# A change to a kernel

A Trainium2 kernel in raw Bass. Each change is traced through the code before it is run; then its result is given, and at the end why.

## The inputs

From the reference program:

~~~python
D_MODEL = 1024
BATCH = 1
SEQ = 256
DEPTH = 2
GRID_W = 64
CTX_LEN = 256
EPS = 1e-6
F32 = jnp.float32
SSD_HEADS = 8
SSD_HEAD_DIM = 64
SSD_INNER = SSD_HEADS * SSD_HEAD_DIM
SSD_GROUPS = 2
SSD_STATE = 128
SSD_CHUNK = 128
SSD_CONV = 3
SSD_GN = SSD_GROUPS * SSD_STATE
SSD_XB = SSD_INNER + SSD_GN
SSD_CONV_DIM = SSD_XB + SSD_GN
ATTN_HEADS = 8
ATTN_KV_HEADS = 2
ATTN_HEAD_DIM = 64
ATTN_Q_PER_KV = ATTN_HEADS // ATTN_KV_HEADS
ATTN_INNER = ATTN_HEADS * ATTN_HEAD_DIM
ATTN_KV_INNER = ATTN_KV_HEADS * ATTN_HEAD_DIM
ATTN_BLOCK = 128
ATTN_SCALE = ATTN_HEAD_DIM ** -0.5
ROPE_THETA = 10000.0
ROPE_AXIS_DIM = ATTN_HEAD_DIM // 2
HY_WIDTH = 512
HY_CONV = 3
HY_BANDS = 16
HY_EMB = 1 + 2 * HY_BANDS
HY_HIDDEN = 64
HY_FAST_DECAY_PCT = 0.3
HY_SLOW_DECAY_PCT = 1.5
HY_TARGET = 1e-2
D_MIX = SSD_INNER + ATTN_INNER + HY_WIDTH
D_FF = ((8 * D_MODEL // 3 + 255) // 256) * 256
N_MOD = 6
OFF_K = 0
OFF_V = OFF_K + ATTN_KV_INNER
OFF_XB = OFF_V + ATTN_KV_INNER
~~~

The reference program's inputs, by name, type and shape:

~~~text
x: float32 [1, 256, 1024]
c: float32 [1, 1024]
ctx: float32 [1, 256, 1024]
c_ctx: float32 [1024]
w_mod: float32 [2, 1024, 6144]
b_mod: float32 [2, 6144]
norm1_g: float32 [2, 1024]
w_in: float32 [2, 1024, 3856]
ssd_conv_w: float32 [2, 3, 1024]
ssd_conv_b: float32 [2, 1024]
ssd_a_log: float32 [2, 2, 8]
ssd_dt_bias: float32 [2, 2, 8]
ssd_d: float32 [2, 8]
ssd_norm_g: float32 [2, 512]
q_norm_g: float32 [2, 64]
k_norm_g: float32 [2, 64]
attn_norm_g: float32 [2, 512]
hy_conv_w: float32 [2, 3, 1536]
hy_conv_b: float32 [2, 1536]
hy_w1: float32 [2, 33, 64]
hy_b1: float32 [2, 64]
hy_freq: float32 [2, 64]
hy_w2: float32 [2, 64, 64]
hy_b2: float32 [2, 64]
hy_w3: float32 [2, 64, 1024]
hy_bias: float32 [2, 512]
hy_norm_g: float32 [2, 512]
w_out: float32 [2, 1536, 1024]
norm2_g: float32 [2, 1024]
w_gu: float32 [2, 1024, 5632]
w_down: float32 [2, 2816, 1024]
final_g: float32 [1024]
~~~

## The kernel

This version passes the check below. Parts that the changes do not touch are left out, as marked.

~~~python
import numpy as np
import concourse.bass as bass
from concourse import mybir
from contextlib import ExitStack
F32 = mybir.dt.float32
F32R = mybir.dt.float32r
ACT = mybir.ActivationFunctionType
ALU = mybir.AluOpType
AX_X = mybir.AxisListType.X
P = 128
D = 1024
L = 256
T = 2 * L
DEPTH = 2
KD = D // P
EPS = 1e-6
HEADS, HD = 8, 64
QKW = (HEADS + 2) * HD
GN = 256
NFREQ = 4
DFF = 2816
MODB = 6 * KD
CW = 256
OFF_K, OFF_XB, OFF_DT, OFF_C, OFF_Q, OFF_Z, OFF_HY = 0, 256, 1024, 1040, 1296, 1808, 2320
V_BMOD, V_N1, V_N2, V_SSDG, V_ATTG, V_HYG, V_SCB, V_HCB, V_FIN = 0, 48, 56, 64, 68, 72, 76, 84, 96
NA = 104
V_SCW, V_HCW, V_C, V_CC = NA, NA + 24, NA + 60, NA + 68
NB = 76
NV = NA + NB
W_IN = ([("xbc", OFF_XB + CW * i, i) for i in range(3)] + [("xbc", OFF_C, 3)]
# ... lines 31 to 33 left out
FFN = [(0, 6), (6, 5)]
STAGES = [("in", 15, 15), ("out", 8, 4), ("gu0", 12, 12), ("down0", 8, 4), ("gu1", 10, 10), ("down1", 8, 4)]
def plan():
    at, g, q = {}, 0, 0
    for l in range(DEPTH):
        for name, chunks, pairs in STAGES:
            at[l, name] = (g, q)
            g, q = g + chunks, q + pairs
    return at
PLAN = plan()
LAST_CHUNK = PLAN[DEPTH - 1, "down1"][0] + 7
HALF = 4 * CW
SMALL_LOADS = 18
CONV_CHUNKS = sum(kind in ("xbc", "hy") for kind, _, _ in W_IN)
CONV_BANK = (5, 6, 7, 0)
MODS = DEPTH * MODB // 2
MODS_BEFORE, MODS_IN, MODS_SSD, MODS_ATT = 9, 11, 8, 8
PV_BEFORE = (0, 8 * T // P)
def ffn_at(l, part):
    return l * sum(n for _, n in FFN) + sum(n for _, n in FFN[:part])
def constants():
# ... lines 55 to 80 left out
    row, col = np.repeat(np.arange(L // 64), 64).astype(f4), np.tile(np.arange(64), L // 64).astype(f4)
# ... lines 82 to 86 left out
def backbone(nc, x, c, ctx_in, c_ctx, w_mod, b_mod, norm1_g, w_in, ssd_conv_w, ssd_conv_b, ssd_a_log,
# ... lines 88 to 90 left out
    with ExitStack() as stack:
        base = (nc.sbuf_base + 63) // 64 * 64
        KB = 1024
        def at(name, kb, shape, dt=F32):
            return nc.alloc_sbuf_tensor_at(name, [P] + shape, dt, offset=base + int(kb * KB))
        def sem(name):
            return stack.enter_context(nc.semaphore(name))
        xT = at("xT", 0, [KD, T])
# ... lines 99 to 109 left out
        c_sq = at("c_sq", 184, [6, P])
        c_fwd = at("c_fwd", 187, [2, 6 * P])
        c_inv = at("c_inv", 193, [NFREQ, L])
        c_rope = at("c_rope", 197, [2, 2, HD])
        vecT = at("vecT", 198, [DEPTH, NV])
        modv = at("modv", 199.5, [DEPTH, MODB, 2])
        amod = at("amod", 200.25, [DEPTH, 2, KD, 2])
        qkg = at("qkg", 200.5, [DEPTH, 2, HD])
# ... lines 118 to 120 left out
        bc16 = at("bc16", 203, [DEPTH, 3, 16])
        cact = at("cact", 203.5, [KD, 2])
        hyc = at("hyc", 203.625, [4])
        (dtr, dab, dmx, dt, adt, cs, ncs, tot, wst, ecs, etot) = (
            at(n, 203.75 + 0.25 * i, [4, 16]) for i, n in enumerate(
                ("dtr", "dab", "dmx", "dt", "adt", "cs", "ncs", "tot", "wst", "ecs", "etot")))
# ... lines 127 to 130 left out
        t_w3, t_decay, t_hyb = at("t_w3", 168, [D]), at("t_decay", 172, [2, 512]), at("t_hyb", 176, [512])
        t_w1, t_w2, t_feats = at("t_w1", 182, [HD]), at("t_w2", 182.25, [HD]), at("t_feats", 182.5, [L])
        t_arg, t_k, t_h = at("t_arg", 64, [L]), at("t_k", 65, [L]), at("t_h", 66, [2, L])
        t_filt = at("t_filt", 68, [2, D])
        t_mod = at("t_mod", 84, [4, 512])
        t_sum, t_diff = at("t_sum", 76, [2, 512]), at("t_diff", 80, [2, 512])
# ... lines 137 to 140 left out
        stag = at("stag", 32, [DEPTH, 2, P])
# ... lines 142 to 153 left out
        em = at("em", 40, [4, T])
# ... lines 155 to 165 left out
        ps = stack.enter_context(nc.psum_tensor("ps", [P, 8, 512], F32))
        MOD, STAT = 4, 5
        ident, ones, trif, trib = (c_sq[:, i, :] for i in range(4))
# ... lines 169 to 173 left out
        m_full = [sem("m_full0"), sem("m_full1")]
        mod_done = sem("mod_done")
# ... lines 176 to 181 left out
        S = {name: sem(name) for name in (
# ... lines 183 to 194 left out
        class Program:
            def __init__(self, eng, me):
                self.eng, self.me = eng, me
                self.made, self.seen, self.points = {}, {}, 0
            def sig(self, ins, name):
                self.made[name] = self.made.get(name, 0) + 1
                ins.then_inc(S[name], 1)
            def after(self, name, k=1):
                if k == 0:
                    return
                self.seen[name] = self.seen.get(name, 0) + k
                self.eng.wait_ge(S[name], self.seen[name])
            def own(self, name):
                self.eng.wait_ge(S[name], self.made[name])
            def link(self, ins):
                self.sig(ins, f"{self.me}_link")
            def settle(self):
                self.own(f"{self.me}_link")
            def chain(self, ins):
                self.link(ins)
                self.settle()
            def barrier(self):
                self.points += 1
                self.eng.drain().then_inc(reached[self.me], 1)
                for e in ("pe", "act", "dve"):
                    if e != self.me:
                        self.eng.wait_ge(reached[e], self.points)
        def tokens(l):
            return T if l == 0 else L
        def tile_orders(d):
            return (2, 3, 0, 1) if d == 0 else (3, 2, 1, 0)
        updates = [(d, s, tile_orders(d)[s], tile_orders(d)[s + 1]) for d in range(2) for s in range(3)]
        def per_head(src, t, d):
            return src[:, t, 8 * d:8 * d + 8].unsqueeze(2).to_broadcast([P, 8, HD])
        def heads(ap):
            return ap.rearrange("p (h d) -> p h d", d=HD)
        block = stack.enter_context(nc.Block())
        @block.sync
        def _(sp):
            sp.dma_start(x_nat[:, 0:2, :], x[0].rearrange("(t p) d -> p t d", p=P)).then_inc(x_full, 16)
            sp.dma_start(x_nat[:, 2:4, :], ctx_in[0].rearrange("(t p) d -> p t d", p=P)).then_inc(x_full, 16)
            for dst, src in ((c_sq, k_sq), (c_fwd, k_fwd), (c_inv, k_inv), (c_rope, k_rope)):
                sp.dma_start(dst[:], src).then_inc(consts_full, 16)
            def load_mod(m, i=0):
                if m >= 2:
                    sp.wait_ge(mod_done, i * 2 + (m - 1))
                src = w_mod[m // 24].rearrange("(k p) n -> p k n", p=P)
                sp.dma_start(m_raw[:, m % 2, :].rearrange("p (k n) -> p k n", n=CW),
                             src[:, :, bass.ds(i * (2 * CW) + (m % 24) * CW, CW)]).then_inc(m_full[m % 2], 16)
            def load_w(g, src, nk, step=0):
                if g >= 2:
                    sp.wait_ge(w_lo_pool, step + (g - 1))
                    sp.wait_ge(w_lo_dve, step + (g - 1))
                sp.dma_start(w_raw[:, g % 2, 0:nk * CW].rearrange("p (k n) -> p k n", n=CW), src)\
                    .then_inc(w_full[g % 2], 16)
            def load_small(l):
                for dst, src in ((t_w1[0:33, :], hy_w1[l]), (t_w2[0:64, :], hy_w2[l]), (t_w3[0:64, :], hy_w3[l]),
                                 (hyc[0:64, 0:1], hy_b1[l].rearrange("(p o) -> p o", o=1)),
                                 (hyc[0:64, 1:2], hy_freq[l].rearrange("(p o) -> p o", o=1)),
                                 (hyc[0:64, 2:3], hy_b2[l].rearrange("(p o) -> p o", o=1)),
                                 (t_hyb[0:1, :], hy_bias[l].rearrange("(o n) -> o n", o=1)),
                                 (t_feats[0:33, :], k_feats), (t_decay[:], k_decay)):
                    sp.dma_start(dst, src).then_inc(hyw_full, 16)
                sp.dma_start(wdt[:], w_in[l].rearrange("(k p) n -> p k n", p=P)[:, :, OFF_DT:OFF_DT + 16])\
                    .then_inc(wdt_full, 16)
            def load_in(l, j):
                load_w(PLAN[l, "in"][0] + j, w_in[l].rearrange("(k p) n -> p k n", p=P)[:, :, W_IN[j][1]:W_IN[j][1] + CW], 8)
# ... lines 262 to 306 left out
            def split(g, step=0):
                pool.wait_ge(w_hi_done, step * 2 + (2 * g + 1))
                nc.gpsimd.tensor_tensor(w_lo[:, g % 2, 0:HALF], w_raw[:, g % 2, 0:HALF],
                                        w_hi[:, g % 2, 0:HALF].bitcast(F32), ALU.subtract).then_inc(w_lo_pool, 1)
# ... lines 311 to 324 left out
        def _(pe):
# ... lines 326 to 328 left out
            def mod_step(m, step, i=0):
                j, k = step // KD, step % KD
                if step == 0:
                    pe.wait_ge(m_full[m % 2], i * 16 + 16 * (m // 2 + 1))
                last = mm(ps[:, MOD, bass.ds(i * 8 + (4 * m + 2 * j), 2)], m_raw[:, m % 2, k * CW + j * P:k * CW + (j + 1) * P],
                          cact[:, k, :], start=(k == 0), stop=(k == KD - 1))
                if step == 2 * KD - 1:
                    last.then_inc(mod_done, 1)
            def mods(first, chunks):
                for m in range(first, first + chunks):
                    for step in range(2 * KD):
                        mod_step(m, step)
            def row_step(m, k0, count):
                if k0 == 0:
                    pe.wait_ge(m_full[m % 2], 16 * (m // 2 + 1))
                o = ps[0:2, 5, 0:CW]
                for k in range(k0, k0 + count):
                    last = mm(o, cact[:, k, :], m_raw[:, m % 2, k * CW:(k + 1) * CW], start=(k == 0), stop=(k == KD - 1))
                if k0 + count == KD:
                    last.then_inc(mod_done, 1)
            def turn_row(m):
                p.after("row_ready")
                for j in range(2):
                    i = 2 * m + j
                    last = transpose(ps[:, MOD, 2 * i:2 * i + 2], m_row[0:2, j * P:(j + 1) * P], ident[0:2, 0:2])
                p.sig(last, "row_turned")
            def product(g, q, first, final, nk, k0, n, hi, lo, step=0, half=0, token_tiles=None, mod=None):
                pe.wait_ge(w_lo_pool, step + (g + 1))
                pe.wait_ge(w_lo_dve, step + (g + 1))
# ... lines 358 to 384 left out
            def project(l, stage, nk, n):
                g0, q0 = PLAN[l, stage]
                with pe.Fori(0, 2) as i:
                    for j in range(4):
                        product(g0 + j, q0 + j // 2, j % 2 == 0, j % 2 == 1, nk, nk * (j % 2), n, f_hi, f_lo,
                                step=i * 4, half=i)
            def stats(n):
                for k in range(KD):
                    p.after("squares")
                    p.sig(mm(ps[:, STAT, 0:n], ones, sqr[:, k % 2, 0:n], start=(k == 0), stop=(k == KD - 1)), "square_summed")
            def to_features(nat, tiles):
                for f in range(4):
                    for t in range(tiles):
                        last = transpose(ps[:, f, t * P:(t + 1) * P], nat[:, t, f * P:(f + 1) * P], ident)
                    p.sig(last, "feat_psum")
            pe.wait_ge(consts_full, 64)
            pe.wait_ge(x_full, 32)
            for k in range(KD):
                if k >= 4:
                    p.after("xT_ready")
                for t in range(4):
                    last = transpose(ps[:, k % 4, t * P:(t + 1) * P], x_nat[:, t, k * P:(k + 1) * P], ident)
                p.sig(last, "x_transposed")
            for l in range(DEPTH):
                n = tokens(l)
                tiles = n // P
                pe.wait_ge(hyw_full, 16 * 9 * (l + 1))
                p.sig(mm(ps[0:64, 6, 0:L], t_w1[0:33, :], t_feats[0:33, :], start=True, stop=True), "filt_psum")
                stats(T)
                p.after("sine_ready")
                p.sig(mm(ps[0:64, 7, 0:L], t_w2[0:64, :], t_h[0:64, 0, :], start=True, stop=True), "filt_psum")
                if l == 0:
                    pe.wait_ge(small_full, 16 * SMALL_LOADS)
                    for i in range(DEPTH):
                        transpose(ps[:, 6, i * NV:i * NV + NA], stag[0:NA, i, 0, :], ident[0:NA, 0:NA])
                        last = transpose(ps[:, 6, i * NV + NA:(i + 1) * NV], stag[0:NB, i, 1, :], ident[0:NB, 0:NB])
                    p.sig(last, "vec_transposed")
                    p.after("cact_ready")
                    for m in range(8):
                        pe.wait_ge(m_full[m % 2], 16 * (m // 2 + 1))
                        for k in range(KD):
                            last = mm(ps[0:2, m // 2, (m % 2) * CW:(m % 2 + 1) * CW], cact[:, k, :],
                                      m_raw[:, m % 2, k * CW:(k + 1) * CW], start=(k == 0), stop=(k == KD - 1))
                        last.then_inc(mod_done, 1)
                    for b in range(4):
                        p.after("mod_rows_copied")
                        for j in range(4):
                            i = 4 * b + j
                            last = transpose(ps[:, MOD, 2 * i:2 * i + 2], t_mod[0:2, b, j * P:(j + 1) * P], ident[0:2, 0:2])
                    p.sig(last, "first_mods")
                p.after("sine_ready")
                for t in range(2):
                    for j in range(2):
                        last = mm(ps[:, 2 * t + j, :], t_h[0:64, 1, t * P:(t + 1) * P], t_w3[0:64, j * 512:(j + 1) * 512],
                                  start=True, stop=True)
                p.sig(last, "filt_psum")
                p.after("taps_ready")
                for b, col, src in ((0, 0, t_sum), (1, P, t_sum), (2, 4 * P, t_diff), (3, 3 * P, t_diff), (6, 5 * P, t_sum)):
                    for t in range(2):
                        last = mm(ps[:, b, :], c_fwd[:, t, col:col + P], src[:, t, :], start=(t == 0), stop=(t == 1))
                p.sig(last, "spectra_psum")
                pe.wait_ge(wdt_split, l + 1)
                p.after("spec_ready")
                for k in range(KD):
                    if l == 0 and k < MODS_BEFORE - 8:
                        mods(8 + k, 1)
                    p.after("h_ready")
                    mm(ps[0:16, 6, :], wdt_hi[:, k, :], h_hi[:, k, :], start=(k == 0), stop=False)
                    mm(ps[0:16, 6, :], wdt_lo[:, k, :], h_hi[:, k, :], start=False, stop=False)
                    last = mm(ps[0:16, 6, :], wdt_hi[:, k, :], h_lo[:, k, :], start=False, stop=(k == KD - 1))
                p.sig(last, "dt_psum")
                g0, q0 = PLAN[l, "in"]
                for j, (kind, col, idx) in enumerate(W_IN):
                    wide = T if kind == "xbc" and idx < 3 else n
                    product(g0 + j, q0 + j, True, True, 8, 0, wide, h_hi, h_lo,
                            token_tiles={"z": tiles, "q": tiles, "kv": 4}.get(kind),
                            mod=(MODS_BEFORE + j, 0) if l == 0 and j < MODS_IN else None)
                    if j == 0:
                        p.after("dt_rows")
                        for t in range(4):
                            last = transpose(ps[:, 7, t * 16:(t + 1) * 16], csT[0:16, t * P:(t + 1) * P], ident[0:16, 0:16])
                        p.sig(last, "dt_turned")
                p.barrier()
                p.after("adt_ready")
                for t in range(4):
                    mm(ps[:, 6, t * 16:t * 16 + 8], trif, adt[:, t, 0:8], start=True, stop=True)
                    mm(ps[:, 6, t * 16 + 8:t * 16 + 16], trib, adt[:, t, 8:16], start=True, stop=True)
                    last = mm(ps[:, 6, 64 + t * 16:64 + t * 16 + 16], ones, adt[:, t, :], start=True, stop=True)
                p.sig(last, "cums_psum")
                for t in range(4):
# ... lines 475 to 512 left out
                def update_psum(u):
                    t = updates[u][2]
                    p.after("xw_ready")
                    for gr in range(2):
                        last = mm(ps[:, 5 + 2 * (u % 2), gr * 256:(gr + 1) * 256], bnat[:, t, gr * P:(gr + 1) * P],
                                  mt[:, u % 2, gr * 256:(gr + 1) * 256], start=True, stop=True)
                    p.sig(last, "state_psum")
# ... lines 520 to 615 left out
            for k in range(KD):
                p.after("y_fin_ready")
                for t in range(2):
                    last = transpose(ps[:, (k // 4) * 2 + t, (k % 4) * P:(k % 4 + 1) * P], y_fin[:, k, t * P:(t + 1) * P], ident)
                p.sig(last, "y_fin_psum")
        @block.scalar
        def _(act):
            A = nc.scalar.activation
            p = Program(act, "act")
            loads = []
            for row, v, cnt in ((V_BMOD, b_mod, 48), (V_N1, norm1_g, 8), (V_N2, norm2_g, 8), (V_SSDG, ssd_norm_g, 4),
                                (V_ATTG, attn_norm_g, 4), (V_HYG, hy_norm_g, 4), (V_SCB, ssd_conv_b, 8),
                                (V_HCB, hy_conv_b, 12)):
                loads.append((stag[row:row + cnt, :, 0, :], v.rearrange("l (j p) -> j l p", p=P)))
            for row, v, cnt in ((V_SCW, ssd_conv_w, 24), (V_HCW, hy_conv_w, 36)):
                loads.append((stag[row - NA:row - NA + cnt, :, 1, :], v.rearrange("l w (j p) -> (w j) l p", p=P)))
            for row, v, half in ((V_FIN, final_g, 0), (V_C - NA, c[0], 1), (V_CC - NA, c_ctx, 1)):
                loads.append((stag[row:row + 8, :, half, :],
                              v.rearrange("(j o p) -> j o p", o=1, p=P).to_broadcast([8, DEPTH, P])))
            for dst, v, cnt in ((bc16[:, :, 0, :], ssd_dt_bias.rearrange("l d h -> l (d h)"), 16),
                                (bc16[:, :, 1, :], ssd_a_log.rearrange("l d h -> l (d h)"), 16),
                                (bc16[:, :, 2, 0:8], ssd_d, 8), (qkg[:, :, 0, :], q_norm_g, HD), (qkg[:, :, 1, :], k_norm_g, HD)):
                loads.append((dst, v.rearrange("(o l) h -> o l h", o=1).to_broadcast([P, DEPTH, cnt])))
            assert len(loads) == SMALL_LOADS, len(loads)
            for dst, src in loads:
                act.dma_start(dst, src).then_inc(small_full, 16)
            def norm(n, src):
                for k in range(KD):
                    if k >= 2:
                        p.after("square_summed")
                    p.sig(A(sqr[:, k % 2, 0:n], src[:, k, 0:n], ACT.Square), "squares")
                p.after("square_summed", 2)
                p.chain(A(lnt[:, 0:n], ps[:, STAT, 0:n], ACT.Ln, scale=1.0 / D, bias=eps1[:, 0:1]))
                p.sig(A(rstd[:, 0:n], lnt[:, 0:n], ACT.Exp, scale=-0.5), "rstd_ready")
            def modulate_h(l, which, n, k0=0, k1=KD):
                for k in range(k0, k1):
                    p.after("hf_ready")
                    if k >= 2:
                        p.after("h_ready")
                    for s in range(n // L):
                        tok = slice(s * L, (s + 1) * L)
                        ins = A(hm[:, k % 2, tok], hf[:, k % 2, tok], ACT.Identity, scale=amod[:, l, which, k, s:s + 1],
                                bias=modv[:, l, 24 * which + k, s:s + 1])
                    p.sig(ins, "hm_ready")
                    p.own("hm_ready")
                    p.sig(A(h_hi[:, k, 0:n], hm[:, k % 2, 0:n], ACT.Copy), "h_hi_ready")
                if k1 == KD:
                    p.after("h_ready", 2)
            def sine(i):
                p.after("arg_ready")
                p.sig(A(t_h[0:64, i, :], t_arg[0:64, :], ACT.Sin), "sine_ready")
            def round_features(l, blk0, gcol, n):
                for f in range(4):
                    p.after("feat_psum")
                    p.sig(A(f_hi[:, blk0 + f, 0:n], ps[:, f, 0:n], ACT.Identity, scale=vecT[:, l, gcol + f:gcol + f + 1]), "f_hi_ready")
            def token_rms(nat, scratch, tiles, name):
                for t in range(tiles):
                    p.chain(A(scratch, nat[:, t, :], ACT.Square, accum_out=st4[:, t:t + 1]))
                p.chain(A(st4[:, 0:tiles], st4[:, 0:tiles], ACT.Ln, scale=1.0 / 512, bias=eps1[:, 0:1]))
                p.sig(A(st4[:, 0:tiles], st4[:, 0:tiles], ACT.Exp, scale=-0.5), name)
            def copy_row(m):
                act.wait_ge(mod_done, m + 1)
                if m > MODS_BEFORE + MODS_IN:
                    p.after("row_turned")
                p.sig(A(m_row[0:2, :], ps[0:2, 5, 0:CW], ACT.Copy), "row_ready")
            def round_w(g, step=0, half=0):
                act.wait_ge(w_full[g % 2], half * 16 + 16 * (g // 2 + 1))
                if g >= 2:
                    act.wait_ge(w_used, step + (g - 1))
                for a in (0, HALF):
                    A(w_hi[:, g % 2, a:a + HALF], w_raw[:, g % 2, a:a + HALF], ACT.Copy).then_inc(w_hi_done, 1)
            p.after("eps_ready")
            for k in range(KD):
                p.after("x_transposed")
                p.sig(A(xT[:, k, :], ps[:, k % 4, :], ACT.Copy), "xT_ready")
            for l in range(DEPTH):
                n = tokens(l)
                tiles = n // P
                norm(T, xT)
                sine(0)
                if l == 0:
                    p.after("vec_transposed")
                    p.link(A(vecT[:].rearrange("p l v -> p (l v)"), ps[:, 6, 0:DEPTH * NV], ACT.Copy))
                    act.wait_ge(small_full, 16 * SMALL_LOADS)
                    p.link(A(bc16[:, :, 1, :], bc16[:, :, 1, :], ACT.Exp))
                    p.settle()
                    A(cact[:, :, 0], vecT[:, 0, V_C:V_C + 8], ACT.Silu)
                    p.sig(A(cact[:, :, 1], vecT[:, 0, V_CC:V_CC + 8], ACT.Silu), "cact_ready")
                    sine(1)
                    round_w(0)
                    for b in range(4):
                        act.wait_ge(mod_done, 2 * b + 2)
                        p.sig(A(t_mod[0:2, b, :], ps[0:2, b, :], ACT.Copy), "mod_rows_copied")
                    round_w(1)
                    modulate_h(0, 0, T)
                else:
                    modulate_h(1, 0, T, 0, 2)
                    sine(1)
                    modulate_h(1, 0, T, 2)
                g0, q0 = PLAN[l, "in"]
                waiting = None
                for j, (kind, col, idx) in enumerate(W_IN):
                    g, q = g0 + j, q0 + j
                    b = 2 * (q % 2)
                    round_w(g + 2)
                    if kind in ("xbc", "hy"):
                        act.wait_ge(w_used, g + 1)
                        for jj in range(2):
                            blk = 2 * idx + jj
                            if kind == "xbc":
                                wide = T if idx < 3 else n
                                dst, wc, bc = xbc[:, blk, 0:wide], V_SCW + 8 + blk, V_SCB + blk
                            else:
                                wide = n
                                dst = (hyv, x1, x0)[blk // 4][:, blk % 4, 0:n]
                                wc, bc = V_HCW + 12 + blk, V_HCB + blk
                            A(dst, ps[:, b + jj, 0:wide], ACT.Identity, scale=vecT[:, l, wc:wc + 1],
                              bias=vecT[:, l, bc:bc + 1]).then_inc(conv_init, 1)
                    if waiting is not None:
                        wq, wi, ww = waiting
                        act.wait_ge(pair_free[wq % 2], wq // 2 + 1)
                        p.link(A(xbc[:, 2 * wi:2 * wi + 2, 0:ww], xbc[:, 2 * wi:2 * wi + 2, 0:ww], ACT.Silu))
                    waiting = (q, idx, T if idx < 3 else n) if kind == "xbc" else None
                    if kind == "z":
                        act.wait_ge(w_used, g + 1)
# ... lines 741 to 809 left out
                def round_stage(stage):
                    g0 = PLAN[l, stage][0]
                    last = l == DEPTH - 1 and stage == "down1"
                    with act.Fori(0, 1 if last else 2) as i:
                        for j in range(4):
                            round_w(g0 + j + 2, i * 4, i * 2)
                    if last:
                        for j in range(4, 6):
                            round_w(g0 + j + 2)
# ... lines 819 to 822 left out
                for part, (c0, cnt) in enumerate(FFN):
                    g0, q0 = PLAN[l, f"gu{part}"]
                    bg = 2 * (q0 % 2)
                    with act.Fori(0, cnt) as i:
# ... lines 827 to 829 left out
                        act.wait_ge(pair_free[(q0 + 1) % 2], i + ((q0 + 1) // 2 + 1))
                        A(f_hi[:, bass.ds(i * 2, 2), 0:n], hidden[:, :, 0:n], ACT.Copy).then_inc(ffn_hi, 1)
                    round_stage(f"down{part}")
                p.barrier()
            norm(L, xT)
        @block.vector
        def _(dve):
            V = nc.vector
            TT, TS, STT = V.tensor_tensor, V.tensor_scalar, V.scalar_tensor_tensor
            p = Program(dve, "dve")
            def normed(n, k0=0, k1=KD):
                if k0 == 0:
                    p.after("rstd_ready")
                def rest(k):
                    p.after("h_hi_ready")
                    p.sig(TT(h_lo[:, k, 0:n], hm[:, k % 2, 0:n], h_hi[:, k, 0:n].bitcast(F32), ALU.subtract), "h_ready")
                for k in range(k0, k1):
                    if k >= 2:
                        rest(k - 2)
                    p.sig(TT(hf[:, k % 2, 0:n], xT[:, k, 0:n], rstd[:, 0:n], ALU.mult), "hf_ready")
                if k1 == KD:
                    rest(KD - 2)
                    rest(KD - 1)
            def split_w(g, step=0):
                dve.wait_ge(w_hi_done, step * 2 + (2 * g + 2))
                TT(w_lo[:, g % 2, HALF:2 * HALF], w_raw[:, g % 2, HALF:2 * HALF],
                   w_hi[:, g % 2, HALF:2 * HALF].bitcast(F32), ALU.subtract).then_inc(w_lo_dve, 1)
            def split_features(l, blk0, gcol, n):
                for f in range(4):
                    p.after("feat_psum")
                    p.after("f_hi_ready")
                    STT(out=f_lo[:, blk0 + f, 0:n], in0=ps[:, f, 0:n], scalar=vecT[:, l, gcol + f:gcol + f + 1],
                        in1=f_hi[:, blk0 + f, 0:n].bitcast(F32), op0=ALU.mult, op1=ALU.subtract)
            def read_mod(l, b0, b1):
                o = l * 2 * MODB
                src = ps[:, MOD, o:o + 2 * MODB].rearrange("p (b s) -> p b s", s=2)
                for s in range(2):
                    p.link(TT(modv[:, l, b0:b1, s], src[:, b0:b1, s], vecT[:, l, V_BMOD + b0:V_BMOD + b1], ALU.add))
                p.settle()
            def scale_mod(l, which):
                for s in range(2):
                    p.link(STT(out=amod[:, l, which, :, s], in0=modv[:, l, 24 * which + 8:24 * which + 16, s], scalar=1.0,
                               in1=vecT[:, l, V_N1 + 8 * which:V_N1 + 8 * which + 8], op0=ALU.add, op1=ALU.mult))
                p.settle()
            def residual(l, stage, gate_blk, n):
                g0, q0 = PLAN[l, stage]
                def two_pairs(i, splits):
                    for pr in range(2):
                        q = q0 + pr
                        b = 2 * (q % 2)
                        if splits > 2 * pr:
                            split_w(g0 + 2 * pr + 2, i * 4)
                        dve.wait_ge(w_used, i * 4 + (g0 + 2 * pr + 2))
                        for jj in range(2):
                            blk = 2 * pr + jj
                            for s in range(n // L):
                                res = xT[:, bass.ds(i * 4 + blk, 1), s * L:(s + 1) * L].rearrange("p o n -> p (o n)")
                                ins = STT(out=res, in0=ps[:, b + jj, s * L:(s + 1) * L],
                                          scalar=modv[:, l, bass.ds(i * 4 + (blk + gate_blk), 1), s:s + 1].rearrange("p o s -> p (o s)"),
                                          in1=res, op0=ALU.mult, op1=ALU.add)
                        ins.then_inc(pair_free[q % 2], 1)
                        if splits > 2 * pr:
                            split_w(g0 + 2 * pr + 3, i * 4)
                last = g0 + 7 == LAST_CHUNK
                with dve.Fori(0, 1 if last else 2) as i:
                    two_pairs(i, 4)
                if last:
                    two_pairs(1, 2)
            p.sig(V.memset(eps1[:, 0:1], EPS), "eps_ready")
            def argument(l, i):
                p.after("filt_psum")
                if i == 1:
                    dve.wait_ge(S["sine_ready"], 2 * l + 1)
                p.chain(TS(t_arg[0:64, :], ps[0:64, 6 + i, 0:L], hyc[0:64, 2 * i:2 * i + 1], hyc[0:64, 1:2], ALU.add, ALU.mult))
                p.chain(TS(t_k[0:64, :], t_arg[0:64, :], 0.15915494309189535, 12582912.0, ALU.mult, ALU.add))
                p.chain(TS(t_k[0:64, :], t_k[0:64, :], 12582912.0, None, ALU.subtract))
                for part in (6.28125, 1.9350051879882812e-03, 3.0199159819567e-07):
                    p.chain(STT(out=t_arg[0:64, :], in0=t_k[0:64, :], scalar=-part, in1=t_arg[0:64, :], op0=ALU.mult, op1=ALU.add))
                p.sig(TS(t_arg[0:64, :], t_arg[0:64, :], 3.1415925, -3.1415925, ALU.min, ALU.max), "arg_ready")
            for l in range(DEPTH):
                n = tokens(l)
                tiles = n // P
                argument(l, 0)
                if l == 0:
                    argument(l, 1)
                    p.after("cact_ready")
                    p.link(TS(bc16[:, :, 1, :], bc16[:, :, 1, :], -1.0, None, ALU.mult))
                    p.link(TS(qkg[:, :, 0, :], qkg[:, :, 0, :], HD ** -0.5, None, ALU.mult))
                    p.settle()
                    p.after("first_mods")
                    read_mod(0, 0, 16)
                    scale_mod(0, 0)
                    split_w(0)
                    split_w(1)
                    normed(T, 0, 2)
                else:
                    dve.wait_ge(mod_done, MODS)
                    read_mod(1, 0, MODB)
                    scale_mod(1, 0)
                    scale_mod(1, 1)
                    normed(T, 0, 2)
                    argument(l, 1)
                p.after("filt_psum")
                for t in range(2):
                    for j in range(2):
                        p.link(TT(t_filt[:, t, j * 512:(j + 1) * 512], ps[:, 2 * t + j, :], t_decay[:, t, :], ALU.mult))
                p.settle()
                p.chain(V.memset(t_filt[0:1, 0, 512:1024], 0.0))
                p.link(TT(t_sum[:], t_filt[:, :, 0:512], t_filt[:, :, 512:1024], ALU.add))
                p.link(TT(t_diff[:], t_filt[:, :, 0:512], t_filt[:, :, 512:1024], ALU.subtract))
                p.settle()
                p.sig(TT(t_sum[0:1, 0, :], t_sum[0:1, 0, :], t_hyb[0:1, :], ALU.add), "taps_ready")
                p.own("taps_ready")
                normed(T, 2, 6)
                p.after("spectra_psum")
                V.tensor_copy(spec[:, 0:4, :], ps[:, 0:4, :])
                p.sig(V.tensor_copy(spec[:, 4, :], ps[:, 6, :]), "spec_ready")
                normed(T, 6)
                p.after("dt_psum")
                p.sig(V.tensor_copy(csT[0:16, :], ps[0:16, 6, :]), "dt_rows")
                p.after("dt_turned")
                p.link(TT(dtr[:], ps[:, 7, 0:64].rearrange("p (t i) -> p t i", i=16),
                          bc16[:, l, 0:1, :].to_broadcast([P, 4, 16]), ALU.add))
                g0, q0 = PLAN[l, "in"]
                blocks = l * 2 * CONV_CHUNKS
                for j, (kind, col, idx) in enumerate(W_IN):
                    g, q = g0 + j, q0 + j
                    b = 2 * (q % 2)
                    split_w(g + 2)
                    if kind in ("xbc", "hy"):
                        wide = T if kind == "xbc" and idx < 3 else n
                        cols = []
                        for jj in range(2):
                            blk = 2 * idx + jj
                            dst = xbc[:, blk, 0:wide] if kind == "xbc" else (hyv, x1, x0)[blk // 4][:, blk % 4, 0:n]
                            w0, w2 = (V_SCW + blk, V_SCW + 16 + blk) if kind == "xbc" else (V_HCW + blk, V_HCW + 24 + blk)
                            cols.append((dst.rearrange("p (s t) -> p s t", t=L),
                                         ps[:, b + jj, 0:wide].rearrange("p (s t) -> p s t", t=L), w0, w2))
                        for d3, p3, w0, w2 in cols:
                            blocks += 1
                            dve.wait_ge(conv_init, blocks)
                            p.link(STT(out=d3[:, :, 1:L], in0=p3[:, :, 0:L - 1], scalar=vecT[:, l, w0:w0 + 1],
                                       in1=d3[:, :, 1:L], op0=ALU.mult, op1=ALU.add))
# ... lines 973 to 977 left out
                        if kind == "hy" and 2 <= idx < 4:
                            dve.wait_ge(pair_free[q % 2], q // 2 + 1)
                            s = slice(2 * (idx - 2), 2 * (idx - 2) + 2)
                            TT(hyv[:, s, 0:n], hyv[:, s, 0:n], x1[:, s, 0:n], ALU.mult)
                    elif kind in ("kv", "q"):
                        dve.wait_ge(w_used, g + 1)
                        for bb in range(2 if kind == "kv" else tiles // 2):
                            src = ps[:, b + bb, :].rearrange("p (t n) -> p t n", t=2)
                            tt = slice(2 * bb, 2 * bb + 2)
                            if kind == "kv":
                                V.tensor_copy(v_nat[:, tt, :], src[:, :, 128:256])
                                ins = V.tensor_copy(qk[:, tt, 512:QKW], src[:, :, 0:128])
                            else:
                                ins = V.tensor_copy(qk[:, tt, idx * CW:(idx + 1) * CW], src)
                        ins.then_inc(pair_free[q % 2], 1)
                p.barrier()
                p.sig(STT(out=dab[:], in0=dtr[:], scalar=-1.0, in1=dtr[:], op0=ALU.mult, op1=ALU.max), "dt_abs")
                p.chain(TS(dtr[:], dtr[:], 0.0, None, ALU.max))
                p.after("softplus_tail")
                p.chain(TT(dt[:], dt[:], dtr[:], ALU.add))
                p.sig(TT(adt[:], dt[:], bc16[:, l, 1:2, :].to_broadcast([P, 4, 16]), ALU.mult), "adt_ready")
                p.after("cums_psum")
                sums = ps[:, 6, 0:P].rearrange("p (a t i) -> p a t i", a=2, i=16)
                p.link(V.tensor_copy(cs[:], sums[:, 0]))
                p.link(V.tensor_copy(tot[:], sums[:, 1]))
                p.settle()
                p.link(TS(ncs[:], cs[:], -1.0, None, ALU.mult))
                p.sig(TT(wst[:], tot[:], cs[:], ALU.subtract), "decays_arg")
                p.after("xs_transposed", 4)
                V.tensor_copy(bnat[:, 0:2, :], ps[:, 5, :].rearrange("p (t n) -> p t n", t=2))
                p.sig(V.tensor_copy(bnat[:, 2:4, :], ps[:, 7, :].rearrange("p (t n) -> p t n", t=2)), "bnat_ready")
                p.after("g_cst_ready")
                p.link(TT(wst[:], wst[:], dt[:], ALU.mult))
                p.settle()
                for h in range(HEADS + 1):
                    if h < HEADS:
                        p.after("cum_rows")
                        if h >= 2:
                            p.own("mt_ready")
                        for d in range(2):
                            for t in range(tiles):
                                ins = STT(out=em[:, 2 * (h % 2) + d, t * P:(t + 1) * P], in0=ps[:, 6 + d, t * P:(t + 1) * P],
                                          scalar=ncs[:, t, d * 8 + h:d * 8 + h + 1], in1=c_sq[:, 4 + d, :],
                                          op0=ALU.add, op1=ALU.add)
                        p.sig(ins, "diff_ready")
                    if h > 0:
                        hh = h - 1
                        p.after("decay_exp")
                        if hh >= 2:
                            p.after("y_head_done")
                        for d in range(2):
                            for t in range(tiles):
                                ins = STT(out=mt[:, 2 * (hh % 2) + d, t * P:(t + 1) * P],
                                          in0=em[:, 2 * (hh % 2) + d, t * P:(t + 1) * P],
                                          scalar=dt[:, t, d * 8 + hh:d * 8 + hh + 1], in1=gT[:, hh // 4, t, :],
                                          op0=ALU.mult, op1=ALU.mult)
                        p.sig(ins, "mt_ready")
                p.after("y_head_done", 2)
                for t in range(tiles):
                    p.chain(TT(heads(ysum[:, t, :]), heads(xsn[:, t, :]),
                               bc16[:, l, 2, 0:8].unsqueeze(2).to_broadcast([P, 8, HD]), ALU.mult))
                    p.link(TT(ysum[:, t, :], ysum[:, t, :], ps[:, t, :], ALU.add))
                p.settle()
                def weigh(u):
                    d, s, t, _ = updates[u]
                    p.sig(TT(heads(mt[:, u % 2, :]), heads(xsn[:, t, :]), per_head(wst, t, d), ALU.mult), "xw_ready")
                def add_state(u):
                    d, t = updates[u][0], updates[u][3]
                    if t < tiles:
                        p.after("yoff_psum")
                        p.sig(TT(heads(yo[:]), heads(ps[:, 6, :]), per_head(ecs, t, d), ALU.mult), "yoff_read")
                        p.own("yoff_read")
                        p.chain(TT(ysum[:, t, :], ysum[:, t, :], yo[:], ALU.add))
                weigh(0)
                weigh(1)
                for u, (d, s, t, _) in enumerate(updates):
                    new, old = mt[:, 2 + u % 2, :], mt[:, 3 - u % 2, :]
                    if s > 0:
                        p.own("state_ready")
                        p.chain(TT(heads(new), heads(old), per_head(etot, t, d), ALU.mult))
                    p.after("state_psum")
# ... lines 1059 to 1121 left out
                for i in range(8 * tiles + 2):
# ... lines 1123 to 1134 left out
                    if i >= 9 and (i - 1) % 8 == 0 or i == 8 * tiles + 1:
                        t = (i - 2) // 8 if i == 8 * tiles + 1 else (i - 9) // 8
                        if i == 8 * tiles + 1 or t < tiles - 1:
                            dve.wait_ge(S["pv_done"], PV_BEFORE[l] + 8 * (t + 1))
                            dve.wait_ge(S["probs_ready"], PV_BEFORE[l] + 8 * (t + 1))
                            s8 = slice((t % 2) * 8, (t % 2) * 8 + 8)
                            p.chain(V.reciprocal(sm[:, 2, s8], sm[:, 1, s8]))
# ... lines 1142 to 1184 left out
                if l == 0:
                    dve.wait_ge(mod_done, MODS_BEFORE + MODS_IN)
                    read_mod(0, 16, MODB)
                    scale_mod(0, 1)
# ... lines 1189 to 1191 left out
                for part, (c0, cnt) in enumerate(FFN):
# ... lines 1193 to 1195 left out
                    with dve.Fori(0, cnt) as i:
                        split_w(g0 + 2, i * 2)
                        dve.wait_ge(pair_free[q0 % 2], i + (q0 // 2 + 1))
                        dve.wait_ge(w_used, i * 2 + (g0 + 2))
                        TT(hidden[:, :, 0:n], gate[:, :, 0:n], ps[:, bu:bu + 2, 0:n], ALU.mult).then_inc(pair_free[(q0 + 1) % 2], 1)
                        split_w(g0 + 3, i * 2)
                        dve.wait_ge(pair_free[(q0 + 1) % 2], i + ((q0 + 1) // 2 + 1))
                        dve.wait_ge(ffn_hi, i + (f0 + 1))
                        TT(f_lo[:, bass.ds(i * 2, 2), 0:n], hidden[:, :, 0:n],
                           f_hi[:, bass.ds(i * 2, 2), 0:n].bitcast(F32), ALU.subtract).then_inc(ffn_lo, 1)
                        dve.wait_ge(ffn_lo, i + (f0 + 1))
                    residual(l, f"down{part}", 40, n)
                p.barrier()
# ... lines 1209 to 1217 left out
_INS = ["x", "c", "ctx", "c_ctx", "w_mod", "b_mod", "norm1_g", "w_in", "ssd_conv_w", "ssd_conv_b", "ssd_a_log",
# ... lines 1219 to 1221 left out
_CONSTS = ["sq", "fwd", "inv", "feats", "decay", "rope"]
def kernel(**inputs):
# ... lines 1224 to 1228 left out
    for name, a in [(n, inputs[n]) for n in _INS] + [(f"const_{n}", tables[n].astype(np.float32)) for n in _CONSTS]:
        a = np.ascontiguousarray(a)
        arrays[f"in_{name}_dram"] = a
        args.append(nc.dram_tensor(f"in_{name}_dram", a.shape, mybir.dt.from_np(a.dtype), kind="ExternalInput").ap())
    args.append(nc.dram_tensor("out_0_dram", (1, L, D), F32, kind="ExternalOutput").ap())
# ... lines 1234 to 1237 left out
~~~

## The check

Each version is built for the chip and then run in the instruction-level simulator with its race detector on. The run must end, and the outputs must be finite and agree with the reference within bounds. A version can fail by a data race, a semaphore race, a deadlock, NaN or inf, wrong values, a read of memory that it has not written, or a refusal by the build. The simulator fills memory that was never written with NaN and refuses most reads of bytes that still belong to an earlier tile.

## Change 1, to the kernel above

~~~diff
--- before.py
+++ after.py
@@ -410,15 +410,28 @@
                 tiles = n // P
                 pe.wait_ge(hyw_full, 16 * 9 * (l + 1))
                 p.sig(mm(ps[0:64, 6, 0:L], t_w1[0:33, :], t_feats[0:33, :], start=True, stop=True), "filt_psum")
+                p.after("sine_ready")
+                p.sig(mm(ps[0:64, 7, 0:L], t_w2[0:64, :], t_h[0:64, 0, :], start=True, stop=True), "filt_psum")
                 stats(T)
                 p.after("sine_ready")
-                p.sig(mm(ps[0:64, 7, 0:L], t_w2[0:64, :], t_h[0:64, 0, :], start=True, stop=True), "filt_psum")
+                for t in range(2):
+                    for j in range(2):
+                        last = mm(ps[:, 2 * t + j, :], t_h[0:64, 1, t * P:(t + 1) * P], t_w3[0:64, j * 512:(j + 1) * 512],
+                                  start=True, stop=True)
+                p.sig(last, "filt_psum")
                 if l == 0:
                     pe.wait_ge(small_full, 16 * SMALL_LOADS)
                     for i in range(DEPTH):
-                        transpose(ps[:, 6, i * NV:i * NV + NA], stag[0:NA, i, 0, :], ident[0:NA, 0:NA])
-                        last = transpose(ps[:, 6, i * NV + NA:(i + 1) * NV], stag[0:NB, i, 1, :], ident[0:NB, 0:NB])
+                        transpose(ps[:, MOD, i * NV:i * NV + NA], stag[0:NA, i, 0, :], ident[0:NA, 0:NA])
+                        last = transpose(ps[:, MOD, i * NV + NA:(i + 1) * NV], stag[0:NB, i, 1, :], ident[0:NB, 0:NB])
                     p.sig(last, "vec_transposed")
+                p.after("taps_ready")
+                for b, col, src in ((0, 0, t_sum), (1, P, t_sum), (2, 4 * P, t_diff), (3, 3 * P, t_diff), (6, 5 * P, t_sum)):
+                    for t in range(2):
+                        last = mm(ps[:, b, :], c_fwd[:, t, col:col + P], src[:, t, :], start=(t == 0), stop=(t == 1))
+                p.sig(last, "spectra_psum")
+                p.after("spec_ready")
+                if l == 0:
                     p.after("cact_ready")
                     for m in range(8):
                         pe.wait_ge(m_full[m % 2], 16 * (m // 2 + 1))
@@ -432,19 +445,7 @@
                             i = 4 * b + j
                             last = transpose(ps[:, MOD, 2 * i:2 * i + 2], t_mod[0:2, b, j * P:(j + 1) * P], ident[0:2, 0:2])
                     p.sig(last, "first_mods")
-                p.after("sine_ready")
-                for t in range(2):
-                    for j in range(2):
-                        last = mm(ps[:, 2 * t + j, :], t_h[0:64, 1, t * P:(t + 1) * P], t_w3[0:64, j * 512:(j + 1) * 512],
-                                  start=True, stop=True)
-                p.sig(last, "filt_psum")
-                p.after("taps_ready")
-                for b, col, src in ((0, 0, t_sum), (1, P, t_sum), (2, 4 * P, t_diff), (3, 3 * P, t_diff), (6, 5 * P, t_sum)):
-                    for t in range(2):
-                        last = mm(ps[:, b, :], c_fwd[:, t, col:col + P], src[:, t, :], start=(t == 0), stop=(t == 1))
-                p.sig(last, "spectra_psum")
                 pe.wait_ge(wdt_split, l + 1)
-                p.after("spec_ready")
                 for k in range(KD):
                     if l == 0 and k < MODS_BEFORE - 8:
                         mods(8 + k, 1)
@@ -639,11 +640,13 @@
             assert len(loads) == SMALL_LOADS, len(loads)
             for dst, src in loads:
                 act.dma_start(dst, src).then_inc(small_full, 16)
-            def norm(n, src):
+            def norm(n, src, between=None):
                 for k in range(KD):
                     if k >= 2:
                         p.after("square_summed")
                     p.sig(A(sqr[:, k % 2, 0:n], src[:, k, 0:n], ACT.Square), "squares")
+                if between is not None:
+                    between()
                 p.after("square_summed", 2)
                 p.chain(A(lnt[:, 0:n], ps[:, STAT, 0:n], ACT.Ln, scale=1.0 / D, bias=eps1[:, 0:1]))
                 p.sig(A(rstd[:, 0:n], lnt[:, 0:n], ACT.Exp, scale=-0.5), "rstd_ready")
@@ -691,27 +694,22 @@
             for l in range(DEPTH):
                 n = tokens(l)
                 tiles = n // P
-                norm(T, xT)
                 sine(0)
+                norm(T, xT, between=lambda: sine(1))
                 if l == 0:
                     p.after("vec_transposed")
-                    p.link(A(vecT[:].rearrange("p l v -> p (l v)"), ps[:, 6, 0:DEPTH * NV], ACT.Copy))
+                    p.link(A(vecT[:].rearrange("p l v -> p (l v)"), ps[:, MOD, 0:DEPTH * NV], ACT.Copy))
                     act.wait_ge(small_full, 16 * SMALL_LOADS)
                     p.link(A(bc16[:, :, 1, :], bc16[:, :, 1, :], ACT.Exp))
                     p.settle()
                     A(cact[:, :, 0], vecT[:, 0, V_C:V_C + 8], ACT.Silu)
                     p.sig(A(cact[:, :, 1], vecT[:, 0, V_CC:V_CC + 8], ACT.Silu), "cact_ready")
-                    sine(1)
                     round_w(0)
                     for b in range(4):
                         act.wait_ge(mod_done, 2 * b + 2)
                         p.sig(A(t_mod[0:2, b, :], ps[0:2, b, :], ACT.Copy), "mod_rows_copied")
                     round_w(1)
-                    modulate_h(0, 0, T)
-                else:
-                    modulate_h(1, 0, T, 0, 2)
-                    sine(1)
-                    modulate_h(1, 0, T, 2)
+                modulate_h(l, 0, T)
                 g0, q0 = PLAN[l, "in"]
                 waiting = None
                 for j, (kind, col, idx) in enumerate(W_IN):
@@ -910,25 +908,7 @@
                 n = tokens(l)
                 tiles = n // P
                 argument(l, 0)
-                if l == 0:
-                    argument(l, 1)
-                    p.after("cact_ready")
-                    p.link(TS(bc16[:, :, 1, :], bc16[:, :, 1, :], -1.0, None, ALU.mult))
-                    p.link(TS(qkg[:, :, 0, :], qkg[:, :, 0, :], HD ** -0.5, None, ALU.mult))
-                    p.settle()
-                    p.after("first_mods")
-                    read_mod(0, 0, 16)
-                    scale_mod(0, 0)
-                    split_w(0)
-                    split_w(1)
-                    normed(T, 0, 2)
-                else:
-                    dve.wait_ge(mod_done, MODS)
-                    read_mod(1, 0, MODB)
-                    scale_mod(1, 0)
-                    scale_mod(1, 1)
-                    normed(T, 0, 2)
-                    argument(l, 1)
+                argument(l, 1)
                 p.after("filt_psum")
                 for t in range(2):
                     for j in range(2):
@@ -940,11 +920,25 @@
                 p.settle()
                 p.sig(TT(t_sum[0:1, 0, :], t_sum[0:1, 0, :], t_hyb[0:1, :], ALU.add), "taps_ready")
                 p.own("taps_ready")
-                normed(T, 2, 6)
                 p.after("spectra_psum")
                 V.tensor_copy(spec[:, 0:4, :], ps[:, 0:4, :])
                 p.sig(V.tensor_copy(spec[:, 4, :], ps[:, 6, :]), "spec_ready")
-                normed(T, 6)
+                if l == 0:
+                    p.after("cact_ready")
+                    p.link(TS(bc16[:, :, 1, :], bc16[:, :, 1, :], -1.0, None, ALU.mult))
+                    p.link(TS(qkg[:, :, 0, :], qkg[:, :, 0, :], HD ** -0.5, None, ALU.mult))
+                    p.settle()
+                    p.after("first_mods")
+                    read_mod(0, 0, 16)
+                    scale_mod(0, 0)
+                    split_w(0)
+                    split_w(1)
+                else:
+                    dve.wait_ge(mod_done, MODS)
+                    read_mod(1, 0, MODB)
+                    scale_mod(1, 0)
+                    scale_mod(1, 1)
+                normed(T)
                 p.after("dt_psum")
                 p.sig(V.tensor_copy(csT[0:16, :], ps[0:16, 6, :]), "dt_rows")
                 p.after("dt_turned")
@@ -1010,16 +1004,6 @@
                 p.link(TT(wst[:], wst[:], dt[:], ALU.mult))
                 p.settle()
                 for h in range(HEADS + 1):
-                    if h < HEADS:
-                        p.after("cum_rows")
-                        if h >= 2:
-                            p.own("mt_ready")
-                        for d in range(2):
-                            for t in range(tiles):
-                                ins = STT(out=em[:, 2 * (h % 2) + d, t * P:(t + 1) * P], in0=ps[:, 6 + d, t * P:(t + 1) * P],
-                                          scalar=ncs[:, t, d * 8 + h:d * 8 + h + 1], in1=c_sq[:, 4 + d, :],
-                                          op0=ALU.add, op1=ALU.add)
-                        p.sig(ins, "diff_ready")
                     if h > 0:
                         hh = h - 1
                         p.after("decay_exp")
@@ -1032,6 +1016,16 @@
                                           scalar=dt[:, t, d * 8 + hh:d * 8 + hh + 1], in1=gT[:, hh // 4, t, :],
                                           op0=ALU.mult, op1=ALU.mult)
                         p.sig(ins, "mt_ready")
+                    if h < HEADS:
+                        p.after("cum_rows")
+                        if h >= 2:
+                            p.own("mt_ready")
+                        for d in range(2):
+                            for t in range(tiles):
+                                ins = STT(out=em[:, 2 * (h % 2) + d, t * P:(t + 1) * P], in0=ps[:, 6 + d, t * P:(t + 1) * P],
+                                          scalar=ncs[:, t, d * 8 + h:d * 8 + h + 1], in1=c_sq[:, 4 + d, :],
+                                          op0=ALU.add, op1=ALU.add)
+                        p.sig(ins, "diff_ready")
                 p.after("y_head_done", 2)
                 for t in range(tiles):
                     p.chain(TT(heads(ysum[:, t, :]), heads(xsn[:, t, :]),
~~~

### Trace

1. The hunks, in order.
- PE 1: the t_w2 matmul (bank 7) moves above `stats(T)`; the t_w3 matmuls (banks 0-3) follow stats; the vec transposes go from bank 6 to bank MOD=4; the spectra matmuls (banks 0-3, 6) and `after("spec_ready")` move above the mod rows.
- PE 2: removes the old copies with their waits (sine_ready, taps_ready, spec_ready), each now present above.
- ACT 1: `norm` gains `between`.
- ACT 2: `sine(0)` before norm, `sine(1)` inside it; vecT is read from bank 4; `modulate_h(l, 0, T)` is whole.
- DVE 1-2: both `argument` calls come first; the mod block and a whole `normed(T)` follow `spec_ready`.
- DVE 3: in the head loop the mt block now precedes the em block; touches em, mt, mt_ready, diff_ready.

2. Deadlock at the layer start, l=0? PE: filt_psum=1. DVE argument(0): arg_ready=1. ACT sine(0): sine_ready=1. PE: bank 7, filt_psum=2, then stats. ACT squares k=0..7, waiting for square_summed 1..6; PE supplies each after squares k. DVE argument(1) needs filt_psum 2 and sine_ready ≥ 1, both met: arg_ready=2. ACT sine(1): sine_ready=2, then square_summed reaches 8. PE t_w3: filt_psum=3. The vec transposes need only small_full. DVE makes taps_ready, PE spectra_psum, DVE spec_ready. ACT makes cact_ready after vec_transposed. Then mod rows, mod_rows_copied, first_mods, read_mod, split_w (w_hi_done from round_w(0), round_w(1), both before modulate_h), normed against modulate_h. No cycle. For l=1 the wait is sine_ready ≥ 3, given by sine(0) of that layer; `mod_done ≥ MODS` counts only layer-0 work. Per-layer counts of every semaphore are unchanged.

3. Banks 6 and 7. The matmul into bank 7 follows sine_ready, hence argument(0). Spectra into bank 6 follow taps_ready, which DVE signals after both arguments. The dt matmul into `ps[0:16, 6]` follows `after("spec_ready")`, still earlier on PE. Closed.

4. Banks 0-3. Does t_w3 overwrite x transposes that ACT still copies? The ACT copies precede sine(0) and the squares; PE has consumed all eight `squares` in stats, and squares read xT written by those copies. In addition sine_ready=2 comes later on ACT's FIFO queue. Spectra overwrite banks 0-3 after taps_ready, behind DVE's `settle` on the t_filt reads. Mod rows `ps[0:2, m // 2]` follow spec_ready; the unsignalled copy of banks 0:4 precedes the signalled copy on DVE's FIFO queue. Later writers of banks 0-3 are the in-stage products, behind `mod_rows_copied` ×4. No unguarded writer.

5. Bank 4. Width DEPTH·NV = 360 ≤ 512, one bank. ACT reads it after vec_transposed and settles before cact_ready; PE's mod transposes into bank 4 follow `after("cact_ready")`. `mods(8, 1)` writes columns 32:36 of bank 4 once PE passes first_mods and wdt_split. DVE's `read_mod(0, 0, 16)` reads columns 0:32 of bank 4 after first_mods. Is there any wait between them? In the old code `p.after("spec_ready")` stood before the k loop, and DVE signalled spec_ready after read_mod. Now spec_ready is signalled before read_mod, and PE consumes it before the mod rows.

6. What stands between `p.sig(last, "first_mods")` and `mods(8 + k, 1)` at k=0 (MODS_BEFORE − 8 = 1, so one call)? Only `pe.wait_ge(wdt_split, l + 1)` and, in mod_step, `m_full[0] ≥ 16·5 = 80`. `p.after("h_ready")` comes after the mods call. Load m=8 waits `mod_done ≥ 7`, a PE signal, so it carries nothing from DVE that PE does not already know. The producer of wdt_split is not in the printed DVE or ACT text before this point. DVE's layer start is printed whole up to the in loop and has no such increment; ACT's likewise; a later place on either engine would deadlock the passing version, because those places depend on the dt matmuls and products. It is therefore made by the pool program, whose lines are left out; a wait there on DVE progress is not shown, and the diff does not change that program.

7. Follow it. PE writes `ps[:, 4, 32:34]` and `34:36` on all 128 partitions with sixteen matmuls, m=8: 4m+2j = 32, 34. DVE reads `src[:, 0:16, s]`, columns 0..31 of bank 4, on 128 partitions, right after first_mods ≥ 1. Both are released by the same event, and no semaphore orders them. The bytes are disjoint, the bank and quadrants the same. The Trainium skill, "PSUM — Partial Sum Buffer", states that two engines on one bank × quadrant collide even at disjoint columns and that PSUM is to be guarded by bank, not address. The printed guards were the taps_ready and spec_ready waits, and both moved. This is a bank conflict, absent of ordering on every schedule.

8. Could wdt_split carry the order through the pool? The pool's `split` waits on w_hi_done, from ACT's round_w. round_w(0) and round_w(1) precede modulate_h and wait on w_full only. A wdt split placed after pool work that depends on DVE's read_mod would need round_w(2), which follows modulate_h, which needs h_ready. That placement is possible in principle, since h_ready does not depend on PE's k loop, but nothing printed shows it; the finding of step 7 rests on the printed lines.

9. SBUF aliases. t_mod sits at 84-92 KiB, t_filt 68-76, t_sum 76-80, t_diff 80-84: disjoint. t_mod is written after spec_ready now, later than every filter use. `normed` writes hf, hm, h_hi, h_lo later than before relative to the filter buffers, after spectra_psum. stag at 32 KiB is read by PE before vec_transposed; sqr, lnt, rstd and spec have placements that are left out. hyc is read by DVE behind filt_psum, behind hyw_full. sine(1) reads t_arg after arg_ready=2; argument(1) rewrites it after sine_ready 2l+1.

10. Head loop. Iteration h now does mt(h−1), then em(h). h=0: em slots 0,1. h=1: mt(0) reads slots 0,1 after decay_exp 1; em(1) writes slots 2,3. h=2: mt(1), then `own("mt_ready")` waits for 2, covering mt(0), the reader of slots 0,1. h=8: mt(7) only. Deadlock needs decay_exp(h−1), or the y_head_done that mt(h−1) waits for, to depend on diff_ready(h), or cum_rows(h) on something later than mt(h−1); ACT and PE lines for this are left out. ACT's exp on em(h−2) is covered by `after("decay_exp")`. Nothing printed fails here.

11. Weighing. Counts and cycles close. The head loop closes on the printed lines. The first fault met is in layer 0, before the dt matmuls: PE's `mods(8, 1)` writing bank 4 against DVE's `read_mod(0, 0, 16)` reading bank 4, unordered since the spec_ready wait moved. The values survive in a simulator because the columns are disjoint, so a pass would need the detector to go by address or an unseen pool wait to order the pair. The forecast is a data race reported as a PSUM bank conflict on bank 4.

Verdict before the run: it fails with a data race (chance of passing: 27 in 100).

### Result

The version failed with a data race.

~~~text
PsumBankConflict: PSUM bank conflict (core 0): PE WRITE(ps) and the earlier DVE READ(ps) both use PSUM bank 4, partitions 0-31, and nothing orders them: the earlier instruction is DVE instruction #29 and engine PE is only synchronized with DVE instructions through #25.
Prior Instruction I-7613 : DVE TensorTensor out=[dt.float32@modv_69_set+1:[[192, 128], [2, 16]]] in=[dt.float32@ps_set+2049:[[4096, 128], [2, 16]], dt.float32@vecT_68_set:[[360, 128], [1, 16]]] op=AluOpType.add  update:S[dve_link]++1
Current Instruction I-1183 :  PE Matmult wait:S[m_full0]>=80 out=[dt.float32@ps_set+2080:[[4096, 128], [1, 2]]] in=[dt.float32@cact_77_set:[[16, 128], [1, 2]], dt.float32@m_raw_57_set:[[4096, 128], [1, 128]]] start_tensor_calc=True stop_tensor_calc=False tile_size=(128, 128) tile_position=(0, 0) 
~~~

## Why change 1 failed

Another version passed the same check. Against the failing version:

~~~diff
--- before.py
+++ after.py
@@ -447,9 +447,9 @@
                     p.sig(last, "first_mods")
                 pe.wait_ge(wdt_split, l + 1)
                 for k in range(KD):
+                    p.after("h_ready")
                     if l == 0 and k < MODS_BEFORE - 8:
                         mods(8 + k, 1)
-                    p.after("h_ready")
                     mm(ps[0:16, 6, :], wdt_hi[:, k, :], h_hi[:, k, :], start=(k == 0), stop=False)
                     mm(ps[0:16, 6, :], wdt_lo[:, k, :], h_hi[:, k, :], start=False, stop=False)
                     last = mm(ps[0:16, 6, :], wdt_hi[:, k, :], h_lo[:, k, :], start=False, stop=(k == KD - 1))
~~~

The message names the pair. The prior instruction is the `s=1` add of `read_mod(0, 0, 16)`: `ps_set+2049` is bank 4 (4·512 = 2048), step 2, 16 elements, so columns 1 to 31. The current one is the first matmul of `mods(8, 1)`: it waits `m_full0>=80` (16·(8//2+1)) and writes `ps_set+2080`, columns 32 and 33.

After `p.sig(last, "first_mods")`, DVE starts `read_mod`, while PE passes only `pe.wait_ge(wdt_split, l + 1)` and the `m_full` wait. In the passing kernel `p.after("spec_ready")` stood before the k loop and DVE signalled `spec_ready` after `read_mod`. The change put `read_mod` after that signal, so PE knows DVE only through #25, the `spec_ready` copy; the two `TS` and the `s=0` add are #26 to #28, and the read is #29.

The rule is in the Trainium skill, "PSUM — Partial Sum Buffer": two engines on one bank × quadrant collide even at disjoint columns. The message agrees.

The repair moves `p.after("h_ready")` above `mods(8 + k, 1)`. DVE signals the first `h_ready` in `normed(T)`, after `read_mod` and its `p.settle()`, so the read is complete before PE writes. This is a cure.

A chip would be harmed whenever the two overlap in time: that page gives a `PSUM_COLLISION` error and mostly wrong data for the reader, here `modv` (not run).

The trace in hindsight. Steps 5 to 7 decided it: they found the moved `spec_ready` wait and the pair on bank 4, with m=8, 80 and columns 32:36 against 0:32 all matching the message. Two clauses, in steps 8 and 9, are false, without effect on the verdict. Step 8 calls a late split of wdt possible in principle, but `round_w(2)` also waits for `w_used` ≥ 1, the signal after which ACT and DVE read a product's banks, and PE's first product comes after its `wdt_split` wait, so that placement would deadlock the passing kernel as well. Step 9 says that `normed` writes hf, hm, h_hi and h_lo; it writes hf and h_lo, and ACT's `modulate_h` writes hm and h_hi. Steps 6 and 8 rested on left-out pool lines and an inference about who makes `wdt_split`; the message settles the order, since PE was synchronized with DVE only through #25, so `wdt_split` carries no such order. Steps 9 and 10 rested on left-out placements and ACT and PE lines; the passing version keeps those buffers and the swapped head loop, so the simulator finds no fault there. The checker goes by bank, which closes the doubt of step 11.

To carry over. When a change moves a signal above work that used to precede it on the same engine, list what that work read and check each later writer on the waiting engine for another wait. For PSUM, compare by bank and quadrant, not by column.
